# A change to a kernel

A Trainium2 kernel in raw Bass. Each change is traced through the code before it is run; then its result is given, and at the end why.

## The inputs

From the reference program:

~~~python
D_MODEL = 1024
BATCH = 1
SEQ = 512
DEPTH = 1
CHUNK = 64
Q_BLOCK = 128
N_HEADS = 8
HEAD_DIM = 64
ATTN_WIDTH = N_HEADS * 2 * HEAD_DIM
POOL_WINDOWS = (2, 4, 8, 16)
POOL_GROUP = 128
N_POOL_GROUPS = len(POOL_WINDOWS)
POOL_WIDTH = N_POOL_GROUPS * POOL_GROUP
IN_WIDTH = 3 * ATTN_WIDTH + POOL_WIDTH
N_BRANCHES = 2
N_BUCKETS = 32
MAX_DISTANCE = 128
MEM_LEN = 256
X_HEADS = 4
X_HEAD_DIM = D_MODEL // X_HEADS
N_EXPERTS = 32
TOP_K = 4
D_FF = D_MODEL
SWIGLU_ALPHA = 1.702
SWIGLU_LIMIT = 7.0
MOE_BLOCK = 128
EPS = 1e-6
kernel_name = "hybrid_diffattn_pool_moe_chunk_causal"
_drawn_inputs = setup_inputs
def setup_inputs(seed: int = 0) -> dict:
    key = jax.random.key(seed)
    ks = iter(jax.random.split(key, 40))
    L = DEPTH
    f32 = jnp.float32
    def nrm(shape, scale):
        return jax.random.normal(next(ks), shape, f32) * scale
    def gain(shape):
        return 1.0 + nrm(shape, 0.05)
    return {
        "x": nrm((BATCH, SEQ, D_MODEL), 1.0),
        "mem": nrm((BATCH, MEM_LEN, D_MODEL), 1.0),
        "norm_mix_g": gain((L, D_MODEL)),
        "w_in": nrm((L, D_MODEL, IN_WIDTH), D_MODEL ** -0.5),
        "lambda_q1": nrm((L, HEAD_DIM), 0.1),
        "lambda_k1": nrm((L, HEAD_DIM), 0.1),
        "lambda_q2": nrm((L, HEAD_DIM), 0.1),
        "lambda_k2": nrm((L, HEAD_DIM), 0.1),
        "rel_bias": nrm((N_BUCKETS, N_HEADS), 0.5),
        "subln_g": gain((L, 2 * HEAD_DIM)),
        "w_attn_up": nrm((L, ATTN_WIDTH, D_MODEL), ATTN_WIDTH ** -0.5),
        "pool_mix": nrm((L, N_POOL_GROUPS, POOL_GROUP, POOL_GROUP), POOL_GROUP ** -0.5),
        "pool_scale": 1.0 + nrm((L, POOL_WIDTH), 0.1),
        "w_pool_up": nrm((L, POOL_WIDTH, D_MODEL), POOL_WIDTH ** -0.5),
        "w_gate": nrm((L, D_MODEL, N_BRANCHES * D_MODEL), D_MODEL ** -0.5),
        "b_gate": nrm((L, N_BRANCHES * D_MODEL), 0.1),
        "w_out": nrm((L, D_MODEL, D_MODEL), D_MODEL ** -0.5),
        "norm_x_g": gain((L, D_MODEL)),
        "norm_mem_g": gain((L, D_MODEL)),
        "w_xq": nrm((L, D_MODEL, D_MODEL), D_MODEL ** -0.5),
        "w_xkv": nrm((L, D_MODEL, 2 * D_MODEL), D_MODEL ** -0.5),
        "w_xo": nrm((L, D_MODEL, D_MODEL), D_MODEL ** -0.5),
        "norm_ffn_g": gain((L, D_MODEL)),
        "w_router": nrm((L, D_MODEL, N_EXPERTS), D_MODEL ** -0.5),
        "b_router": nrm((L, N_EXPERTS), 0.01),
        "w_gu": nrm((L, N_EXPERTS, D_MODEL, 2 * D_FF), D_MODEL ** -0.5),
        "b_gu": nrm((L, N_EXPERTS, 2 * D_FF), 0.01),
        "w_down": nrm((L, N_EXPERTS, D_FF, D_MODEL), D_FF ** -0.5),
        "b_down": nrm((L, N_EXPERTS, D_MODEL), 0.01),
        "final_norm_g": gain((D_MODEL,)),
    }
def setup_inputs(seed=0):
    import zlib
    import numpy as np
    out = dict(_drawn_inputs(seed))
    spreads = {}
    factors = {'norm_x_g': 4.396, 'b_gu': 8.0, 'b_down': 8.0}
    for name, (base, spread) in spreads.items():
        noise = np.random.default_rng([zlib.crc32(name.encode()), seed]).standard_normal(out[name].shape)
        drawn = base * np.exp(spread * noise) if base else spread * noise
        out[name] = __import__('jax').numpy.asarray(drawn.astype(out[name].dtype))
    for name, factor in factors.items():
        out[name] = (out[name] * factor).astype(out[name].dtype)
    return out
~~~

## The kernel

This version passes the check below. Parts that the changes do not touch are left out, as marked.

~~~python
import math
from contextlib import ExitStack
import concourse.bass as bass
from concourse import mybir
from concourse.alu_op_type import AluOpType as ALU
F32 = mybir.dt.float32
F32R = mybir.dt.float32r
BF16 = mybir.dt.bfloat16
I32 = mybir.dt.int32
U32 = mybir.dt.uint32
ACT = mybir.ActivationFunctionType
AX = mybir.AxisListType
P = 128
D = 1024
KT = D // P
T = 512
TT = T // P
HEADS = 8
HD = 64
WINDOWS = (2, 4, 8, 16)
PAD = 16
CHUNK = 64
MEM = 256
XH = 4
E = 32
TOPK = 4
CAP = 96
EXTRA = T * TOPK // CAP
BLOCKS = E + EXTRA + 1
EPS = 1e-6
LAM_INIT = 0.8 - 0.6 * math.exp(0.0)
RELW = 640
NEG = -1e30
LIMIT = 7.0
ALPHA = 1.702
RING = 4
RAWS = 6
FIRST = 3
QTS = (0, 3, 1, 2)
UW = 2048
KB = 1024
SB0 = 16512
GROUPS = [("u", 1, 2, "dve"), ("q", 1, 2, "act"), ("k", 1, 2, "act"), ("v", 1, 2, "act"),
# ... lines 44 to 50 left out
    def __init__(self, name, c, index, first_unit, units, emptier, order):
        self.name, self.c, self.index = name, c, index
        self.first_unit, self.units = first_unit, units
        self.end_unit = first_unit + units
        self.emptier = emptier
        self.emptied = order + 1
        self.bank = 4 * (index % 2)
def plan_chunks():
    chunks, unit, emptied = [], 0, {"act": 0, "dve": 0, "fill": 0}
    for name, n, units, emptier in GROUPS:
        for _ in range(n):
            c = sum(ch.name == name for ch in chunks)
            chunks.append(Chunk(name, c, len(chunks), unit, units, emptier, emptied[emptier]))
            unit += units
            emptied[emptier] += 1
    return chunks, unit
CHUNKS, DENSE_UNITS = plan_chunks()
assert DENSE_UNITS % RING == 0
OF = {name: [c for c in CHUNKS if c.name == name] for name, *_ in GROUPS}
FILL = OF["q"][1:] + OF["k"][1:] + OF["v"][1:] + OF["g0"]
TILE_MMS = 3 * KT
CHUNK_MMS = 4 * TILE_MMS
STEPS = HEADS * TT
def filled(it):
    if it >= STEPS + 2:
        return CHUNK_MMS * len(FILL)
    return min(17 * max(min(it + 1, 17), 0) + 9 * max(it - 16, 0), CHUNK_MMS * len(FILL))
def unit_filled(u):
    n = u - FILL[0].first_unit
    return CHUNK_MMS * (n // 2) + (3 * TILE_MMS + TILE_MMS // 2 if n % 2 == 0 else CHUNK_MMS)
VEC_ROWS = (("norm_mix_g", 8), ("norm_x_g", 8), ("norm_mem_g", 8), ("norm_ffn_g", 8), ("b_gate", 16),
            ("pool_scale", 4), ("subln_g", 1))
def bucket(rel):
    n = abs(rel)
    large = min(8 + sum(n * n >= 64 * 2 ** j for j in range(1, 9)), 15)
    return (16 if rel > 0 else 0) + (n if n < 8 else large)
def bucket_runs():
    runs = []
    for c in range(RELW):
        b = bucket(c - (T - 1))
        if runs and runs[-1][0] == b:
            runs[-1][2] = c + 1
        else:
            runs.append([b, c, c + 1])
    return runs
BUCKET_RUNS = bucket_runs()
def vec_column(name):
    at = 0
    for n, rows in VEC_ROWS:
        if n == name:
            return at
        at += rows
    raise KeyError(name)
def build(nc, A, out):
    with ExitStack() as ctx:
        def at(name, kb, shape, dt=F32):
            return nc.alloc_sbuf_tensor_at(name, shape, dt, offset=SB0 + int(kb * KB))
        small_at = [204 * KB]
        def small(name, shape, dt=F32):
            size = 4 if dt != BF16 else 2
            for n in shape[1:]:
                size *= n
            here = small_at[0]
            small_at[0] += (size + 31) // 32 * 32
            assert SB0 + small_at[0] <= 229344, name
            return nc.alloc_sbuf_tensor_at(name, shape, dt, offset=SB0 + here)
        def sem(name):
            return ctx.enter_context(nc.semaphore(name))
# ... lines 119 to 123 left out
        hThi = at("hThi", 96, [P, KT, T], F32R)
        hTlo = at("hTlo", 112, [P, KT, T], F32R)
        mergedhi = at("mergedhi", 96, [P, KT, T], F32R)
        mergedlo = at("mergedlo", 112, [P, KT, T], F32R)
        hxThi = at("hxThi", 96, [P, KT, T], F32R)
        hxTlo = at("hxTlo", 112, [P, KT, T], F32R)
# ... lines 130 to 134 left out
        x_raw = at("x_raw", 128, [P, TT, D])
# ... lines 136 to 139 left out
        aThi = at("aThi", 144, [P, HEADS, T], F32R)
        aTlo = at("aTlo", 160, [P, HEADS, T], F32R)
        gate1 = at("gate1", 144, [P, KT, T])
        X = at("X", 160, [P, TT, D])
# ... lines 144 to 189 left out
        stat = small("stat", [P, 5, 4])
# ... lines 191 to 197 left out
        mhalf = small("mhalf", [P, 1])
# ... lines 199 to 201 left out
        def later(name, shape, dt=F32):
            size = 4 if dt != BF16 else 2
            for n in shape[1:]:
                size *= n
            here = late[0]
            late[0] += (size + 31) // 32 * 32
            return nc.alloc_sbuf_tensor_at(name, shape, dt, offset=SB0 + here)
# ... lines 209 to 256 left out
        ps = ctx.enter_context(nc.psum_tensor("ps", [P, 8, 512], F32))
        hf_rows = nc.dram_tensor("hf_rows", [T + CAP, D], F32, kind="Internal").ap()
        slot_table = nc.dram_tensor("slot_table", [CAP * BLOCKS, 2], I32, kind="Internal").ap()
        moe_rows = nc.dram_tensor("moe_rows", [T + CAP, D], F32, kind="Internal").ap()
        bias_rows = nc.dram_tensor("bias_rows", [HEADS, P, RELW], F32, kind="Internal").ap()
        raw_landed = [sem(f"raw_landed{i}") for i in range(RAWS)]
        hi_done, lo_done, unit_used = sem("hi_done"), sem("lo_done"), sem("unit_used")
        act_emptied, dve_emptied = sem("act_emptied"), sem("dve_emptied")
        x_in = [sem(f"x_in{t}") for t in range(TT)]
        vecs_in, lam_in, rel_in, first_in, poolw_in, mem_in, x_again, wr_in = (
            sem(n) for n in ("vecs_in", "lam_in", "rel_in", "first_in", "poolw_in", "mem_in", "x_again", "wr_in"))
        gains_in, braw_in = sem("gains_in"), sem("braw_in")
        const_step, const_ready = sem("const_step"), sem("const_ready")
        chain = sem("chain")
        vec_ps, vec_ready = sem("vec_ps"), sem("vec_ready")
        sq_done, norm_ready, turned, turn_hi, turn_lo = (
            sem(n) for n in ("sq_done", "norm_ready", "turned", "turn_hi", "turn_lo"))
        lam_dots, lam_exp = sem("lam_dots"), sem("lam_exp")
        biasrep_ready, biasrep_out = sem("biasrep_ready"), sem("biasrep_out")
        bias_in, bias_masked = sem("bias_in"), sem("bias_masked")
        pool_ready, pool_ps, mix_ready, mix_hi, mix_lo = (
            sem(n) for n in ("pool_ready", "pool_ps", "mix_ready", "mix_hi", "mix_lo"))
        logits_ps, z_ready, neg_ready, exp_ready, w_ready, wT_ps, wT_ready, av_ps, av_read, asq_ready = (
            sem(n) for n in ("logits_ps", "z_ready", "neg_ready", "exp_ready", "w_ready", "wT_ps", "wT_ready",
                             "av_ps", "av_read", "asq_ready"))
        asum_ready = sem("asum_ready")
        aeps_ready, ascale_ready, aT_ps, aT_hi, aT_lo = (
            sem(n) for n in ("aeps_ready", "ascale_ready", "aT_ps", "aT_hi", "aT_lo"))
        tile_filled, tile_emptied, gate0_ready = sem("tile_filled"), sem("tile_emptied"), sem("gate0_ready")
        rel_negated = sem("rel_negated")
# ... lines 287 to 313 left out
        NORM_X, NORM_MEM, NORM_HX, NORM_FFN, NORM_OUT = range(5)
        SQ_BEFORE = {NORM_X: 0, NORM_MEM: TT, NORM_HX: TT + 2, NORM_FFN: 2 * TT + 2}
        W = {"q": (A["w_in"][0], 0), "k": (A["w_in"][0], D), "v": (A["w_in"][0], 2 * D), "u": (A["w_in"][0], 3 * D),
             "g0": (A["w_gate"][0], 0), "ya": (A["w_attn_up"][0], 0), "g1": (A["w_gate"][0], D),
             "yb": (A["w_pool_up"][0], 0), "xk": (A["w_xkv"][0], 0), "xv": (A["w_xkv"][0], D),
             "out": (A["w_out"][0], 0), "xq": (A["w_xq"][0], 0), "xo": (A["w_xo"][0], 0)}
        UNITS = [(ch, h) for ch in CHUNKS for h in range(ch.units)]
        MAIN, TAIL = DENSE_UNITS - 4, DENSE_UNITS
        def landed(u):
            return 16 * (u // RING + 1)
        def moe_landed(m):
            dense_loads = DENSE_UNITS // RING if m % RAWS < RING else 0
            return 16 * (dense_loads + m // RAWS + 1)
        @block.sync
        def _(sp):
            for t in range(TT):
                sp.dma_start(x_raw[:, t, :], A["x"][0, t * P:(t + 1) * P, :]).then_inc(x_in[t], 16)
            sp.wait_ge(vecs_in, 16 * len(VEC_ROWS))
            def dense_unit(u):
                ch, half = UNITS[u]
                w, col = W[ch.name]
                if u >= RING:
                    sp.wait_ge(lo_done, u - RING + 1)
                src = w[half * 512:half * 512 + 512, col + ch.c * 512:col + ch.c * 512 + 512]
                dst = raw[:, u % RING, :].rearrange("p (k n) -> p k n", k=4)
                sp.dma_start(dst, src.rearrange("(k p) n -> p k n", p=P)).then_inc(raw_landed[u % RING], 16)
            for u in range(DENSE_UNITS):
                dense_unit(u)
            def gate_up_unit(e, k, m, lo_value=None):
                src = A["w_gu"][0][bass.ds(e, 1), k * P:(k + 1) * P, :].rearrange("a p n -> p (a n)")
                if lo_value is not None:
                    sp.wait_ge(lo_done, lo_value)
                sp.dma_start(raws[m % RAWS], src).then_inc(raw_landed[m % RAWS], 16)
            def down_unit(e, j, m, lo_value):
                src = A["w_down"][0][bass.ds(e, 1), 2 * j * P:(2 * j + 2) * P, :].rearrange(
                    "a (k p) n -> p (a k) n", p=P)
                sp.wait_ge(lo_done, lo_value)
                sp.dma_start(raws[m % RAWS].rearrange("p (k n) -> p k n", k=2), src
                             ).then_inc(raw_landed[m % RAWS], 16)
            for k in range(RING):
                gate_up_unit(0, k, k, DENSE_UNITS + k - RING + 1)
            sp.wait_ge(bias3_ready, 1)
            for k in range(RING, RAWS):
                gate_up_unit(0, k, k)
            for k in range(RAWS, KT):
                gate_up_unit(0, k, k, DENSE_UNITS + k - RAWS + 1)
            with sp.Fori(1, E) as i:
                for k in range(KT):
                    gate_up_unit(i, k, k + 8, 12 * i + MAIN + k - RAWS + 1)
                for j in range(4):
                    down_unit(i - 1, j, j + 16, 12 * i + MAIN + 8 + j - RAWS + 1)
            for j in range(4):
                down_unit(E - 1, j, j + 8, 12 * E + MAIN + j - RAWS + 1)
            sp.wait_ge(ctl_ready, 1)
            n_over = sp.value_load(ctl[0:1, EXTRA:EXTRA + 1], min_val=0, max_val=EXTRA)
            with sp.If(n_over > 0):
                with sp.Fori(0, n_over) as n:
                    e = sp.value_load(ctl[0:1, bass.ds(n, 1)], min_val=0, max_val=E - 1)
                    for k in range(KT):
                        gate_up_unit(e, k, k, 12 * n + (TAIL + 12 * E + k - RAWS + 1))
                    for j in range(4):
                        down_unit(e, j, j + 8, 12 * n + (TAIL + 12 * E + 8 + j - RAWS + 1))
            sp.wait_ge(moe_done, 1)
            for t in range(TT):
                sp.dma_start(added[:, t, :], moe_rows[t * P:(t + 1) * P, :]).then_inc(part_in[t], 16)
            for t in range(TT):
                sp.wait_ge(fin_ready, t + 1)
                sp.dma_start(out[0, t * P:(t + 1) * P, :], fin[:, t, :]).then_inc(out_stored, 16)
            sp.wait_ge(out_stored, 16 * TT)
        @block.gpsimd
        def _(pool):
            g = nc.gpsimd
            g.memset(ones[:, :], 1.0).then_inc(const_step, 1)
            g.memset(ident[:, :], 0.0).then_inc(const_step, 1)
            pool.wait_ge(const_step, 2)
            g.affine_select(out=ident[:, :], in_=ident[:, :], compare_op=ALU.not_equal, fill=1.0, base=0,
                            pattern=[[-1, P]], channel_multiplier=1).then_inc(const_ready, 1)
            g.affine_select(out=lower[:, :], in_=ones[:, :], compare_op=ALU.is_gt, fill=0.0, base=0,
                            pattern=[[1, P]], channel_multiplier=-1).then_inc(const_ready, 1)
            pool.dma_start(relrow[:, :, :].rearrange("p b h -> p (b h)"), A["rel_bias"].rearrange(
                "(a b) h -> a (b h)", a=1).broadcast_to([P, E * HEADS])).then_inc(rel_in, 16)
            for n, name in enumerate(("lambda_q1", "lambda_k1", "lambda_q2", "lambda_k2")):
                pool.dma_start(lamrow[:, n, :], A[name][0:1, :].broadcast_to([P, HD])).then_inc(lam_in, 16)
            pool.dma_start(first16[:, :, :].rearrange("p g t -> p (g t)"), A["first_means"].broadcast_to([P, 4 * PAD])
                           ).then_inc(first_in, 16)
            pool.dma_start(poolw[:, :, :], A["pool_mix"][0].rearrange("g c d -> c g d")).then_inc(poolw_in, 16)
            pool.dma_start(wr[:, :, :], A["w_router"][0].rearrange("(k p) e -> p k e", p=P)).then_inc(wr_in, 16)
            pool.wait_ge(rel_in, 16)
            g.tensor_scalar(relrow[:, :, :], relrow[:, :, :], -1.0, None, ALU.mult).then_inc(rel_negated, 1)
            pool.wait_ge(rel_negated, 1)
            for b, c0, c1 in BUCKET_RUNS:
                g.tensor_copy(biasrep[:, :, c0:c1], relrow[:, b, :].unsqueeze(2).broadcast_to([P, HEADS, c1 - c0])
                              ).then_inc(biasrep_ready, 1)
            pool.wait_ge(biasrep_ready, len(BUCKET_RUNS))
            pool.dma_start(bias_rows.rearrange("h p c -> p h c"), biasrep[:, :, :]).then_inc(biasrep_out, 16)
            pool.wait_ge(biasrep_out, 16)
            pool.wait_ge(sq_done, TT)
            def load_bias(h):
                src = bass.AP(tensor=bias_rows.tensor, offset=h * P * RELW + P - 1, ap=[[RELW - 1, P], [1, T]])
                pool.dma_start(relbias[:, h % 2, :], src).then_inc(bias_in, 16)
            def mask_bias(h):
                pool.wait_ge(bias_in, 16 * (h + 1))
                g.memset(relbias[0:CHUNK, h % 2, T - CHUNK:T], -NEG).then_inc(bias_masked, 1)
            g.memset(mhalf[:, :], -0.5).then_inc(const_step, 1)
            pool.wait_ge(const_step, 3)
            load_bias(0)
            mask_bias(0)
            load_bias(1)
            mask_bias(1)
            for st in range(STEPS):
                pool.wait_ge(exp_ready, 2 * st + 2)
                g.tensor_scalar(aeps[:, st:st + 1], att[:, st % 8, 4:5], att[:, st % 8, 4:5], 2 * HD * EPS, ALU.mult,
                                ALU.mult).then_inc(aeps_ready, 1)
                pool.wait_ge(aeps_ready, st + 1)
                pool.wait_ge(asq_ready, st + 1)
                g.tensor_tensor(aeps[:, st:st + 1], aeps[:, st:st + 1], ssa[:, st:st + 1], ALU.add
                                ).then_inc(asum_ready, 1)
# ... lines 431 to 457 left out
            g.memset(mark[:, :], 0.0)
            g.memset(empty[:, :, 1], 0).then_inc(const_step, 1)
            g.iota(empty[:, :, 0], [[0, BLOCKS]], base=T, channel_multiplier=1).then_inc(late_const, 1)
            g.iota(iota_e[:, :], [[1, E]], base=0, channel_multiplier=0,
                   allow_small_or_imprecise_dtypes=True).then_inc(late_const, 1)
            g.iota(over_base[:, :], [[-1, E]], base=E - 1, channel_multiplier=0,
                   allow_small_or_imprecise_dtypes=True).then_inc(late_const, 1)
            g.iota(iota_j[:, :], [[1, EXTRA]], base=0, channel_multiplier=0,
                   allow_small_or_imprecise_dtypes=True).then_inc(late_const, 1)
            g.iota(entry[:, :, 0].rearrange("p (t k) -> p t k", t=TT), [[P, TT], [0, TOPK]], base=0, channel_multiplier=1
                   ).then_inc(late_const, 1)
            g.iota(tokf[:, :], [[P, TT]], base=0, channel_multiplier=1,
                   allow_small_or_imprecise_dtypes=True).then_inc(late_const, 1)
            g.iota(iota_s[:, :], [[1, CAP]], base=0, channel_multiplier=0,
                   allow_small_or_imprecise_dtypes=True).then_inc(late_const, 1)
            g.memset(pick[:, :], 1.0).then_inc(const_step, 1)
            for n in range(3):
                pool.wait_ge(const_step, 5 + n)
                g.affine_select(out=pick[E * n:E * n + E, :], in_=pick[E * n:E * n + E, :], compare_op=ALU.is_equal,
                                fill=0.0, base=0, pattern=[[-1, E]], channel_multiplier=1).then_inc(const_step, 1)
            pool.wait_ge(const_step, 8)
            pool.wait_ge(late_const, 7)
            pool.dma_start(slot_table.rearrange("(s b) a -> s (b a)", b=BLOCKS), empty[:, :, :].rearrange("s b a -> s (b a)")
                           ).then_inc(table_zeroed, 16)
            def gather(block_column, copied, turned_before):
                pool.wait_ge(table_in, 16)
                pool.wait_ge(x_turned, turned_before)
                g.tensor_copy(idx_cur[:, :], slots[:, bass.ds(block_column, 1), 0]).then_inc(idx_copied, 1)
                pool.wait_ge(rows_zeroed, 16 * (TT + 2))
                pool.wait_ge(hf_stored, 16 * TT)
                pool.wait_ge(idx_copied, copied)
                g.indirect_dma_start(out=xg[:, :], out_offset=None, in_=hf_rows,
                                     in_offset=bass.IndirectOffsetOnAxis(ap=idx_cur[:, :], axis=0)
                                     ).then_inc(gathered, 16)
            def select(sel, e, ready, biased=None, used=None):
                pool.wait_ge(const_step, 8)
                if used is not None:
                    pool.wait_ge(biased, used)
                g.tensor_copy(sel[:, 0:CAP], pick[:, bass.ds(e, 1)].broadcast_to([3 * E, CAP])).then_inc(ready, 1)
            def add_rows(block_column, ready, before=None):
                if before is not None:
                    pool.wait_ge(y_added, before)
                g.tensor_copy(ycur[:, :], slots[:, bass.ds(block_column, 1), :].rearrange("s b a -> s (b a)")
                              ).then_inc(ycur_ready, 1)
                pool.wait_ge(rows_zeroed, 16 * (TT + 2))
                pool.wait_ge(y_copied, ready)
                pool.wait_ge(ycur_ready, ready)
                g.tensor_tensor(mark[:, 0:1], ident[0:1, 0:1], ident[0:1, 1:2], ALU.add)
                g.indirect_dma_start(out=moe_rows, out_offset=bass.IndirectOffsetOnAxis(ap=ycur[:, 0:1], axis=0),
                                     in_=ybuf[:, :], in_offset=None, compute_op=ALU.add).then_inc(y_added, 16)
            def gather_first(e):
                pool.wait_ge(first_ready, e + 1)
                g.indirect_dma_start(out=xg[:, :], out_offset=None, in_=hf_rows,
                                     in_offset=bass.IndirectOffsetOnAxis(ap=first_idx[:, e:e + 1], axis=0)
                                     ).then_inc(gathered, 16)
# ... lines 513 to 565 left out
        def _(act):
            s = nc.scalar
            prepared = [0]
            def prep(u):
                act.wait_ge(raw_landed[u % RING], landed(u))
                if u >= RING:
                    act.wait_ge(unit_used, u - RING + 1)
                s.activation(whi[:, u % RING, :], raw[:, u % RING, :], ACT.Copy).then_inc(hi_done, 1)
            def prep_to(end):
                while prepared[0] < min(end, DENSE_UNITS + RING):
                    prep(prepared[0])
                    prepared[0] += 1
            def squares(which, tiles, src, junk):
                for t in tiles:
                    if t > 0:
                        act.wait_ge(sq_done, SQ_BEFORE[which] + t)
                    s.activation(junk, src(t), ACT.Square, accum_out=stat[:, which, t:t + 1]).then_inc(sq_done, 1)
            def turn_evac(turn, base, hi, gcol):
                for k in range(KT):
                    act.wait_ge(turned, KT * turn + k + 1)
                    s.activation(hi[:, k, :], ps[:, (base + k) % 8, :], ACT.Copy, scale=vecT[:, gcol + k:gcol + k + 1]
                                 ).then_inc(turn_hi, 1)
            def read_chunk(ch, tile, last=4, extra=None, held_back=0):
                act.wait_ge(unit_used, ch.end_unit)
                if extra:
                    act.wait_ge(*extra)
                for i in range(last):
                    ins = tile(i, ps[:, ch.bank + i, :])
                ins.then_inc(act_emptied, 1)
                prep_to(ch.end_unit + RING - held_back)
            row = 0
            for name, rows in VEC_ROWS:
                act.dma_start(vecs[row:row + rows, :], A[name][0].rearrange("(r p) -> r p", p=P)).then_inc(vecs_in, 16)
                row += rows
            for t in range(TT):
                act.wait_ge(x_in[t], 16)
                if t > 0:
                    act.wait_ge(sq_done, t)
                s.activation(junk0[:, :], x_raw[:, t, :], ACT.Square, accum_out=stat[:, NORM_X, t:t + 1]
                             ).then_inc(sq_done, 1)
            prep_to(2)
            act.wait_ge(vec_ready, 1)
# ... lines 608 to 632 left out
            def turn_head(h):
                act.wait_ge(aT_ps, h + 1)
                s.activation(aThi[:, h, :], ps[:, 5, :], ACT.Copy, scale=gsub).then_inc(aT_hi, 1)
            read = 0
            for it in range(STEPS + 4):
# ... lines 638 to 687 left out
            def gate1_evac(ch):
                read_chunk(ch, lambda i, b: s.activation(
                    gate1[:, 4 * ch.c + i, :], b, ACT.Sigmoid,
                    bias=vecT[:, bg + 8 + 4 * ch.c + i:bg + 8 + 4 * ch.c + i + 1]))
# ... lines 692 to 719 left out
            def cross_out(h):
                for j in range(2):
                    act.wait_ge(xo_ps, 2 * h + j + 1)
                    s.activation(oThi[:, 2 * h + j, :], ps[:, 4 + j, :], ACT.Copy).then_inc(xo_hi, 1)
# ... lines 724 to 757 left out
            def hi(m, raw_value, used_value):
                act.wait_ge(raw_landed[m % RAWS], raw_value)
                act.wait_ge(unit_used, used_value)
                s.activation(whi[:, m % RING, :], raws[m % RAWS], ACT.Copy).then_inc(hi_done, 1)
            def gate(i1):
                act.wait_ge(glu_ready, i1)
                s.activation(sig[:, :], glu[:, :], ACT.Sigmoid, scale=ALPHA).then_inc(sig_ready, 1)
            def x_part(i1):
                act.wait_ge(x_turned, i1)
                s.activation(xhi[:, :, 0:CAP], ps[:, 6:8, :].rearrange("p b (k n) -> p (b k) n", n=P)[:, :, 0:CAP], ACT.Copy
                             ).then_inc(x_hi, 1)
            def a_part(i1):
                act.wait_ge(a_turned, i1)
                s.activation(ahi[:, :, 0:CAP], ps[:, 6:8, :].rearrange("p b (k n) -> p (b k) n", n=P)[:, :, 0:CAP], ACT.Copy
                             ).then_inc(a_hi, 1)
            def weigh(i1, used_value):
                act.wait_ge(ycur_ready, i1)
                act.wait_ge(unit_used, used_value)
                s.activation(ybuf[:, :], ps[0:CAP, 4:6, :].rearrange("p b n -> p (b n)"), ACT.Copy, scale=ycur[:, 1:2].bitcast(F32)
                             ).then_inc(y_copied, 1)
            U = DENSE_UNITS
# ... lines 779 to 785 left out
            def block(i, last=False):
                for j in range(4, 12):
                    if j == 7:
                        a_part(i + 0)
                    hi(j + 8, 32 * i + (moe_landed(j + 8) - 32), 12 * i + (MAIN + j - RING + 1))
                gate(i + 1)
                x_part(i + 2)
                for j in range(12, 16):
                    if last and j == 13:
                        a_part(i + 1)
                    hi(j + 8, 32 * i + (moe_landed(j + 8) - 32), 12 * i + (MAIN + j - RING + 1))
                weigh(i + 0, 12 * i + (MAIN + 12))
# ... lines 798 to 813 left out
            for t in range(TT):
                act.wait_ge(fin_sq, t + 1)
                if t > 0:
                    act.wait_ge(sq_done, 3 * TT + 2 + t)
                s.activation(junk_out[:, :], X[:, t, :], ACT.Square, accum_out=stat[:, NORM_OUT, t:t + 1]
                             ).then_inc(sq_done, 1)
        @block.vector
        def _(dve):
# ... lines 822 to 824 left out
            def link(ins):
                links[0] += 1
                ins.then_inc(chain, 1)
                dve.wait_ge(chain, links[0])
            def prep_to(end):
                while prepared[0] < min(end, DENSE_UNITS + RING):
                    u = prepared[0]
                    dve.wait_ge(hi_done, u + 1)
                    v_.tensor_tensor(wlo[:, u % RING, :], raw[:, u % RING, :], whi[:, u % RING, :].bitcast(F32),
                                     ALU.subtract).then_inc(lo_done, 1)
                    prepared[0] += 1
            def rstd(sums, width):
                n = sums.shape[-1]
                y, t = newton[:, 0, 0:n], newton[:, 1, 0:n]
                link(v_.tensor_scalar(sums, sums, 1.0 / width, EPS, ALU.mult, ALU.add))
                link(v_.tensor_scalar(y.bitcast(I32), sums.bitcast(I32), -0.5, float(0x5F3759DF), ALU.mult, ALU.add))
                for step in range(3):
                    link(v_.scalar_tensor_tensor(out=t, in0=y, scalar=-0.5, in1=y, op0=ALU.mult, op1=ALU.mult))
                    link(v_.tensor_tensor(t, t, sums, ALU.mult))
                    link(v_.scalar_tensor_tensor(out=sums if step == 2 else y, in0=t, scalar=1.5, in1=y, op0=ALU.add,
                                                 op1=ALU.mult))
            def norm(which, tiles, dst, src):
                dve.wait_ge(sq_done, SQ_BEFORE[which] + tiles[-1] + 1)
                rstd(stat[:, which, tiles[0]:tiles[-1] + 1], D)
                for t in tiles:
                    v_.tensor_scalar(dst(t), src(t), stat[:, which, t:t + 1], None, ALU.mult).then_inc(norm_ready, 1)
            def turn_evac(turn, base, hi, lo, gcol, ks=range(KT)):
                for k in ks:
                    dve.wait_ge(turn_hi, KT * turn + k + 1)
                    v_.scalar_tensor_tensor(out=lo[:, k, :], in0=ps[:, (base + k) % 8, :], scalar=vecT[:, gcol + k:gcol + k + 1],
                                            in1=hi[:, k, :].bitcast(F32), op0=ALU.mult, op1=ALU.subtract
                                            ).then_inc(turn_lo, 1)
            dve.wait_ge(vec_ps, 1)
            link(v_.tensor_copy(vecT[:, :], ps[:, 6, 0:53]))
            sub = vec_column("subln_g")
            v_.tensor_scalar(gsub, vecT[:, sub:sub + 1], (1.0 - LAM_INIT) * math.sqrt(2 * HD), None, ALU.mult
                             ).then_inc(vec_ready, 1)
            norm(NORM_X, range(TT), lambda t: x_raw[:, t, :], lambda t: x_raw[:, t, :])
            prep_to(1)
            turn_evac(0, OF["u"][0].bank, hThi, hTlo, vec_column("norm_mix_g"), range(KT // 2))
            prep_to(2)
            turn_evac(0, OF["u"][0].bank, hThi, hTlo, vec_column("norm_mix_g"), range(KT // 2, KT))
            dve.wait_ge(lam_in, 64)
            for n in range(2):
                ins = v_.tensor_tensor_reduce(lamjunk[:, n, :], lamrow[:, 2 * n, :], lamrow[:, 2 * n + 1, :], 1.0, 0.0,
                                              ALU.mult, ALU.add, lam4[:, n:n + 1])
            ins.then_inc(lam_dots, 1)
            dve.wait_ge(lam_exp, 1)
            link(v_.tensor_tensor(lam4[:, 4:5], lam4[:, 3:4], lam4[:, 2:3], ALU.subtract))
            link(v_.tensor_scalar(lam4[:, 4:5], lam4[:, 4:5], -LAM_INIT, None, ALU.add))
# ... lines 875 to 912 left out
            def turn_head(h):
                dve.wait_ge(aT_hi, h + 1)
                v_.scalar_tensor_tensor(out=aTlo[:, h, :], in0=ps[:, 5, :], scalar=gsub,
                                        in1=aThi[:, h, :].bitcast(F32), op0=ALU.mult, op1=ALU.subtract
                                        ).then_inc(aT_lo, 1)
            for it in range(STEPS + 4):
                if it < STEPS:
# ... lines 920 to 935 left out
                if 0 <= st < STEPS:
# ... lines 937 to 943 left out
                    v_.scalar_tensor_tensor(out=wts[:, b, 0:n], in0=zexp[:, b, 1, 0:n], scalar=att[:, a, 7:8],
                                            in1=zexp[:, b, 0, 0:n], op0=ALU.mult, op1=ALU.add).then_inc(w_ready, 1)
                if it % TT == 1 and it > 2 * TT:
                    turn_head(it // TT - 2)
# ... lines 948 to 974 left out
            for ch in OF["yb"]:
# ... lines 976 to 983 left out
                for i in range(4):
                    k = 4 * ch.c + i
                    v_.tensor_tensor(branch[:, k, :], branch[:, k, :], gate1[:, k, :], ALU.add).then_inc(merged_f, 1)
            for k in range(KT):
                dve.wait_ge(merged_h, k + 1)
# ... lines 989 to 992 left out
            def residual(half, ch, first_done, count):
                if half == 0:
                    dve.wait_ge(first_done, count)
                else:
                    dve.wait_ge(unit_used, ch.end_unit)
                for i in range(2):
                    x = X[:, 2 * half + i, :]
                    ins = v_.tensor_tensor(x, ps[:, ch.bank + 2 * i:ch.bank + 2 * i + 2, :].rearrange(
                        "p b n -> p (b n)"), x, ALU.add)
                ins.then_inc(dve_emptied, 1)
# ... lines 1003 to 1009 left out
            def cross_out(h):
                for j in range(2):
                    dve.wait_ge(xo_hi, 2 * h + j + 1)
                    v_.tensor_tensor(oTlo[:, 2 * h + j, :], ps[:, 4 + j, :], oThi[:, 2 * h + j, :].bitcast(F32),
                                     ALU.subtract).then_inc(xo_lo, 1)
# ... lines 1015 to 1038 left out
            for half in range(2):
                residual(half, OF["xo"][half], xo_first, 1)
                dve.wait_ge(sq_done, SQ_BEFORE[NORM_FFN] + 2 * half + 2)
                rstd(stat[:, NORM_FFN, 2 * half:2 * half + 2], D)
                for t in (2 * half, 2 * half + 1):
# ... lines 1044 to 1048 left out
            def lo(m, hi_value):
                dve.wait_ge(hi_done, hi_value)
                v_.tensor_tensor(wlo[:, m % RING, :], raws[m % RAWS], whi[:, m % RING, :].bitcast(F32),
                                 ALU.subtract).then_inc(lo_done, 1)
            def x_part(i1):
                dve.wait_ge(x_hi, i1)
                v_.tensor_tensor(xlo[:, :, 0:CAP], ps[:, 6:8, :].rearrange("p b (k n) -> p (b k) n", n=P)[:, :, 0:CAP],
                                 xhi[:, :, 0:CAP].bitcast(F32), ALU.subtract).then_inc(x_ready, 1)
            def a_part(i1):
                dve.wait_ge(a_hi, i1)
                v_.tensor_tensor(alo[:, :, 0:CAP], ps[:, 6:8, :].rearrange("p b (k n) -> p (b k) n", n=P)[:, :, 0:CAP],
                                 ahi[:, :, 0:CAP].bitcast(F32), ALU.subtract).then_inc(a_ready, 1)
# ... lines 1061 to 1103 left out
            def first_index(e, bank):
                dve.wait_ge(first_ps, e + 1)
                v_.tensor_copy(first_idx[:, e:e + 1], ps[0:CAP, bank, 0:1]).then_inc(first_ready, 1)
# ... lines 1107 to 1159 left out
            U = DENSE_UNITS
# ... lines 1161 to 1164 left out
            def block(i, last=False):
                for j in range(4, 12):
                    if j == 7:
                        a_part(i + 0)
                    lo(j + 8, 12 * i + (MAIN + j + 1))
                gate(i + 1, 12 * i + (MAIN + 8))
                x_part(i + 2)
                for j in range(12, 16):
                    if last and j == 13:
                        a_part(i + 1)
                    lo(j + 8, 12 * i + (MAIN + j + 1))
# ... lines 1176 to 1188 left out
            for t in range(TT):
                dve.wait_ge(part_in[t], 16)
                v_.tensor_tensor(X[:, t, :], X[:, t, :], added[:, t, :], ALU.add).then_inc(fin_sq, 1)
            for t in range(0, TT, 2):
                dve.wait_ge(sq_done, 3 * TT + 2 + t + 2)
                rstd(stat[:, NORM_OUT, t:t + 2], D)
                for tt in (t, t + 1):
# ... lines 1196 to 1199 left out
        def _(pe):
            t_ = nc.tensor
            def split_product(dst, first, second, start, stop):
                t_.matmul(dst, first[0], second[0], start=start, stop=False)
                t_.matmul(dst, first[0], second[1], start=False, stop=False)
                return t_.matmul(dst, first[1], second[0], start=False, stop=stop)
            def free_banks(ch):
                if ch.name == "ya":
                    pe.wait_ge(av_read, STEPS)
                    pe.wait_ge(tile_emptied, 4 * len(FILL))
                elif ch.index >= 2:
                    old = CHUNKS[ch.index - 2]
                    pe.wait_ge(act_emptied if old.emptier == "act" else dve_emptied, old.emptied)
            def dense(ch, act_hi, act_lo, feature_major, ready=None, n=T, tiles=4):
                free_banks(ch)
                kts = 4 * ch.units
                for half in range(ch.units):
                    u = ch.first_unit + half
                    if ready:
                        pe.wait_ge(ready[0], ready[1][half])
                    pe.wait_ge(lo_done, u + 1)
                    for kk in range(4):
                        k = 4 * half + kk
                        for i in range(tiles):
                            if feature_major:
                                col = kk * 512 + i * P
                                first = (whi[:, u % RING, col:col + P], wlo[:, u % RING, col:col + P])
                                second = (act_hi[:, k, 0:n], act_lo[:, k, 0:n])
                                dst = ps[:, ch.bank + i, 0:n]
                            else:
                                first = (act_hi[:, k, i * P:(i + 1) * P], act_lo[:, k, i * P:(i + 1) * P])
                                second = (whi[:, u % RING, kk * 512:kk * 512 + 512],
                                          wlo[:, u % RING, kk * 512:kk * 512 + 512])
                                dst = ps[:, ch.bank + i, :]
                            mm = split_product(dst, first, second, k == 0, k == kts - 1)
                    mm.then_inc(unit_used, 1)
            def dense_by_tokens(chunks, act_hi, act_lo, first_done):
                for half, ch in enumerate(chunks):
# ... lines 1238 to 1253 left out
                    if half == 0:
                        mm.then_inc(first_done, 1)
            def turn(base, src, ready, before, done, second=None):
                for pair in range(2):
                    for k0 in (0, KT // 2):
                        if pair == 0 and k0 and second is not None:
                            pe.wait_ge(*second)
                        for t in (2 * pair, 2 * pair + 1):
                            pe.wait_ge(ready, before + t + 1)
                            for k in range(k0, k0 + KT // 2):
                                tr = t_.transpose(ps[:, (base + k) % 8, t * P:(t + 1) * P],
                                                  src[t][:, k * P:(k + 1) * P], ident[:, :])
                                if t == TT - 1:
                                    tr.then_inc(done, 1)
            pe.wait_ge(const_ready, 2)
            pe.wait_ge(vecs_in, 16 * len(VEC_ROWS))
            t_.transpose(ps[:, 6, 0:53], vecs[:, :], ident[0:53, 0:53]).then_inc(vec_ps, 1)
            pe.wait_ge(vec_ready, 1)
            turn(OF["u"][0].bank, [x_raw[:, t, :] for t in range(TT)], norm_ready, 0, turned)
            halves = (KT // 2, KT)
            dense(OF["u"][0], hThi, hTlo, True, (turn_lo, halves))
            dense(OF["q"][0], hThi, hTlo, True)
            dense(OF["k"][0], hThi, hTlo, True)
            dense(OF["v"][0], hThi, hTlo, False)
            pe.wait_ge(poolw_in, 16)
            pe.wait_ge(pool_ready, 4)
            free_banks(OF["pm"][0])
            for g in range(4):
                t_.matmul(ps[:, OF["pm"][0].bank + g, :], poolw[:, g, :], mixT[:, g, :], start=True, stop=True
                          ).then_inc(pool_ps, 1)
            pe.wait_ge(act_emptied, OF["v"][0].emptied)
            pe.wait_ge(dve_emptied, OF["pm"][0].emptied)
            def fill():
# ... lines 1287 to 1318 left out
            def fill_to(count):
                while issued[0] < count:
                    next(filler)
                    issued[0] += 1
            def logits(st):
                h, qt = st // TT, QTS[st % TT]
                n = P * (qt + 1)
                if st >= 1:
                    pe.wait_ge(z_ready, 2 * st)
                if st == HEADS // 2 * TT:
                    pe.wait_ge(tile_emptied, 8)
                for m in range(2):
                    mm = t_.matmul(ps[:, m, 0:n], qa[m * HD:(m + 1) * HD, h, qt * P:(qt + 1) * P],
                                   kT[m * HD:(m + 1) * HD, h, 0:n], start=True, stop=True)
                mm.then_inc(logits_ps, 1)
            logits(0)
            def turn_head(h):
                pe.wait_ge(av_read, TT * (h + 1))
                if h >= 1:
                    pe.wait_ge(aT_lo, h)
                for q in range(TT):
                    tr = t_.transpose(ps[:, 5, q * P:(q + 1) * P], qa[:, h, q * P:(q + 1) * P], ident[:, :])
                tr.then_inc(aT_ps, 1)
# ... lines 1342 to 1364 left out
                    if st == HEADS // 2 * TT:
                        pe.wait_ge(tile_emptied, 12)
                    qt = QTS[st % TT]
                    for kb in range(qt + 1):
                        mm = t_.matmul(ps[:, 3 + st % 2, 0:P], wtsT[:, st % 2, kb, :], v[:, h, kb, :],
                                       start=kb == 0, stop=kb == qt)
                    mm.then_inc(av_ps, 1)
                if it < STEPS:
                    fill_to(filled(it))
            fill_to(filled(STEPS + 2))
            turn_head(HEADS - 1)
            for ch in OF["ya"]:
                dense(ch, aThi, aTlo, True, (aT_lo, (4, 8)))
            dense(OF["g1"][0], hThi, hTlo, True)
            mt = OF["mt"][0]
            free_banks(mt)
            for t in range(MEM // P):
                pe.wait_ge(norm_ready, TT + t + 1)
                for k in range(KT):
                    tr = t_.transpose(ps[:, mt.bank + k // 2, k % 2 * MEM + t * P:k % 2 * MEM + (t + 1) * P],
                                      mem_raw[:, t, k * P:(k + 1) * P], ident[:, :])
                    if t == MEM // P - 1:
                        tr.then_inc(turned, 1)
            dense(OF["g1"][1], hThi, hTlo, True)
            pe.wait_ge(mix_lo, 4)
            for ch in OF["yb"]:
                dense(ch, mixhi, mixlo, True)
            for ch in OF["xk"]:
                dense(ch, mThi, mTlo, True, n=MEM)
            for ch in OF["xv"]:
                dense(ch, mThi, mTlo, False, tiles=MEM // P)
            pe.wait_ge(merged_l, KT)
            dense_by_tokens(OF["out"], mergedhi, mergedlo, out_first)
            pe.wait_ge(dve_emptied, OF["out"][0].emptied)
            turn(OF["xq"][0].bank, [xn[:, t, :] for t in range(TT)], norm_ready, TT + MEM // P, turned, (dve_emptied, OF["out"][1].emptied))
            for ch in OF["xq"]:
                dense(ch, hxThi, hxTlo, True, (turn_lo, (KT + KT // 2, 2 * KT)))
            pe.wait_ge(act_emptied, OF["xq"][-1].emptied)
            def cross_logits(st):
                h, qt = st // TT, st % TT
                if st >= 2:
                    pe.wait_ge(xexp, st - 1)
                for j in range(2):
                    mm = t_.matmul(ps[:, st % 2, 0:MEM], qxT[:, 2 * h + j, qt * P:(qt + 1) * P], kxT[:, 2 * h + j, :],
                                   start=j == 0, stop=j == 1)
                mm.then_inc(xl_ps, 1)
            cross_logits(0)
            for it in range(XH * TT + 2):
                if it + 1 < XH * TT:
# ... lines 1414 to 1440 left out
            ROUTER, TURNED = OF["xo"][0].bank, OF["xo"][0].bank + 1
# ... lines 1442 to 1455 left out
            def first_slots(e, bank):
                for t in range(TT):
                    pe.wait_ge(first_sel_ready, TT * e + t + 1)
                    mm = t_.matmul(ps[0:CAP, bank, 0:1], first_sel[:, e, t, :], tokf[:, t:t + 1], start=t == 0,
                                   stop=t == TT - 1)
                mm.then_inc(first_ps, 1)
# ... lines 1462 to 1468 left out
            def turn_x(i1, free=None):
                pe.wait_ge(gathered, 16 * i1)
                if free is not None:
                    pe.wait_ge(a_ready, free)
                for k in range(KT):
                    tr = t_.transpose(ps[:, 6 + k // 4, k % 4 * P:k % 4 * P + CAP], xg[:, k * P:(k + 1) * P],
                                      ident[0:CAP, 0:CAP])
                tr.then_inc(x_turned, 1)
            def turn_a(i1, free):
                pe.wait_ge(hid_ready, i1)
                pe.wait_ge(x_ready, free)
                for k in range(KT):
                    tr = t_.transpose(ps[:, 6 + k // 4, k % 4 * P:k % 4 * P + CAP], hid[:, k * P:(k + 1) * P],
                                      ident[0:CAP, 0:CAP])
                tr.then_inc(a_turned, 1)
# ... lines 1484 to 1520 left out
            U = DENSE_UNITS
# ... lines 1522 to 1537 left out
INPUTS = ["x", "mem", "norm_mix_g", "w_in", "lambda_q1", "lambda_k1", "lambda_q2", "lambda_k2", "rel_bias",
# ... lines 1539 to 1541 left out
def shape_constants(np):
    means = np.array([[1.0 / min(t + 1, w) for w in WINDOWS for t in range(PAD)]], np.float32)
    return {"first_means": means}
def kernel(**inputs):
# ... lines 1546 to 1550 left out
    for name, a in list(((n, inputs[n]) for n in INPUTS)) + list(shape_constants(np).items()):
        a = np.ascontiguousarray(a)
        arrays[f"in_{name}"] = a
        handles[name] = nc.dram_tensor(f"in_{name}", a.shape, mybir.dt.from_np(a.dtype), kind="ExternalInput").ap()
    out = nc.dram_tensor("out", (1, T, D), F32, kind="ExternalOutput").ap()
# ... lines 1556 to 1559 left out
~~~

## The check

Each version is built for the chip and then run in the instruction-level simulator with its race detector on. The run must end, and the outputs must be finite and agree with the reference within bounds. A version can fail by a data race, a semaphore race, a deadlock, NaN or inf, wrong values, a read of memory that it has not written, or a refusal by the build. The simulator fills memory that was never written with NaN and refuses most reads of bytes that still belong to an earlier tile. The race detector takes semaphore waits and drains, with what follows from them, as order. Queue order serves between TensorE's matmuls and transposes, except in the row-tile case below; on another engine it does not order a compute instruction's write after an earlier compute instruction's read, whatever the distance. It also counts as data races, when nothing orders them, two engines on one PSUM bank and 32-partition quadrant, reads included; two matmuls from different row tiles of one tiling mode into one bank and quadrant; and two Pool instructions in which different Q7 cores both read or both write the same 16 partitions, the cores being counted from each operand's start partition. A wait on an engine's compute instruction covers its earlier compute instructions. Most reads of SBUF or PSUM bytes last written under another tensor's name are refused, padding included.

## Change 1, to the kernel above

~~~diff
--- before.py
+++ after.py
@@ -1215,11 +1215,11 @@
                 kts = 4 * ch.units
                 for half in range(ch.units):
                     u = ch.first_unit + half
-                    if ready:
-                        pe.wait_ge(ready[0], ready[1][half])
                     pe.wait_ge(lo_done, u + 1)
                     for kk in range(4):
                         k = 4 * half + kk
+                        if ready:
+                            pe.wait_ge(ready[0], ready[1] + k + 1)
                         for i in range(tiles):
                             if feature_major:
                                 col = kk * 512 + i * P
@@ -1270,8 +1270,7 @@
             t_.transpose(ps[:, 6, 0:53], vecs[:, :], ident[0:53, 0:53]).then_inc(vec_ps, 1)
             pe.wait_ge(vec_ready, 1)
             turn(OF["u"][0].bank, [x_raw[:, t, :] for t in range(TT)], norm_ready, 0, turned)
-            halves = (KT // 2, KT)
-            dense(OF["u"][0], hThi, hTlo, True, (turn_lo, halves))
+            dense(OF["u"][0], hThi, hTlo, True, (turn_lo, 0))
             dense(OF["q"][0], hThi, hTlo, True)
             dense(OF["k"][0], hThi, hTlo, True)
             dense(OF["v"][0], hThi, hTlo, False)
@@ -1374,7 +1373,7 @@
             fill_to(filled(STEPS + 2))
             turn_head(HEADS - 1)
             for ch in OF["ya"]:
-                dense(ch, aThi, aTlo, True, (aT_lo, (4, 8)))
+                dense(ch, aThi, aTlo, True, (aT_lo, 0))
             dense(OF["g1"][0], hThi, hTlo, True)
             mt = OF["mt"][0]
             free_banks(mt)
@@ -1398,7 +1397,7 @@
             pe.wait_ge(dve_emptied, OF["out"][0].emptied)
             turn(OF["xq"][0].bank, [xn[:, t, :] for t in range(TT)], norm_ready, TT + MEM // P, turned, (dve_emptied, OF["out"][1].emptied))
             for ch in OF["xq"]:
-                dense(ch, hxThi, hxTlo, True, (turn_lo, (KT + KT // 2, 2 * KT)))
+                dense(ch, hxThi, hxTlo, True, (turn_lo, KT))
             pe.wait_ge(act_emptied, OF["xq"][-1].emptied)
             def cross_logits(st):
                 h, qt = st // TT, st % TT
~~~

### Trace

1. Hunks in order.
 - `dense`: the per-half wait `ready[1][half]` goes. Inside `for kk`, a wait for `ready[1] + k + 1` comes in, after `pe.wait_ge(lo_done, u + 1)`. It touches the semaphores `turn_lo` and `aT_lo`, and the order of writes to `ps[:, ch.bank + i]`.
 - `u` call: thresholds on `turn_lo` go from (4, 8) to 1..8. Buffers are hThi/hTlo.
 - `ya` calls: `aT_lo` goes from (4, 8) to 1..8. Buffers are aThi/aTlo.
 - `xq` calls: `turn_lo` goes from (12, 16) to 9..16. Buffers are hxThi/hxTlo.

2. Are the operands ready? `turn_evac` on DVE increments `turn_lo` once per k after writing `lo[:, k, :]`, having waited for `turn_hi >= KT * turn + k + 1`. For turn 0, k=0 reads hThi/hTlo[:, 0] after value 1, k=3 after 4, k=7 after 8. Each plane the matmul reads is written by then, hi included through the DVE wait. For hx the values are 9..16, and `KT + k + 1` agrees. For `ya`, `turn_head(h)` increments `aT_lo` to h+1 and plane k is head k, so k+1 agrees. Operand reads are covered.

3. Can the new waits hang? The DVE order is `norm`, `prep_to(1)`, evacuation of k=0..3, `prep_to(2)`, evacuation of k=4..7. None of these printed evacuations waits on the u matmuls. `prep_to(2)` waits on `hi_done` 2, and ACT prepares unit 1 without a `unit_used` wait, since u < RING. The PE waits are monotone: `lo_done` 1, `turn_lo` 1..4, `lo_done` 2, `turn_lo` 5..8. No cycle appears here.

4. What else did the old threshold 4 order? `dense` writes more than it reads by k: for each kk, `for i in range(tiles)` writes `ps[:, ch.bank + i, 0:n]`, four banks. Chunk u is the first in GROUPS, so index 0 and `bank = 4 * (0 % 2)` = 0. Its first trip, k=0, writes banks 0, 1, 2 and 3 with start=True.

5. Who holds those banks? `turn(OF["u"][0].bank, ...)` puts transposes in `ps[:, (base + k) % 8, ...]`, so feature block k sits in bank k, banks 0..7. The DVE evacuation reads `in0=ps[:, (base + k) % 8, :]` for k = 0, 1, 2, 3. Under the old code, `turn_lo >= 4` meant the DVE reads of banks 0..3 were complete, and ACT's too through `turn_hi`. Banks 4..7 are not written by chunk u, so the second half needed no more.

6. Replay with the new code. The DVE finishes k=0 and `turn_lo` becomes 1. `lo_done` is already 1, because `prep_to(1)` precedes the evacuation. PE passes `turn_lo >= 1` and runs the three products for i=0 into bank 0, which is free. It then runs i=1 into bank 1, i=2 into bank 2 and i=3 into bank 3, with no further wait until k=1. The DVE reads of bank 1 (k=1), bank 2 and bank 3 come after increment 1, and nothing orders them against these writes.

7. Does another wait close this? `free_banks(ch)` does nothing for u: its name is not "ya" and its index is below 2. `lo_done` 1 predates k=0 on the DVE. `turn_hi` is not waited on by PE here. The conflict is therefore unordered, PE writing and DVE reading the same bank and all four quadrants. The Trainium skill's PSUM page says a matmul write against a VectorE read of one bank and quadrant at once is a collision and needs a semaphore guard by bank. If PE wins, hTlo and possibly hThi planes 1..3 would also be built from partial products.

8. `xq`: same shape. `turn(OF["xq"][0].bank, ...)` places block k in bank (base+k)%8, and the chunk writes base..base+3 at k=0 after only `turn_lo >= 9`. Blocks 1..3 are still being read, so it repeats the fault later. Second chunk: the first has already waited for 16, so it is clean.

9. `ya`: the head turns use bank 5. The passing code could start ya[0] with head 7 still in bank 5, as it waited only for 4, so its banks must be 0..3. ya[1] starts after 8 was waited for. PE's `turn_head(7)` already waited for `aT_lo` 7, so values 1..7 hold at once, and only k=7 really waits. This hunk closes.

10. Weighing: operands, counts and progress hold. The first fault met is in chunk u: bank 1..3 writes unordered against the DVE evacuation, present on every schedule because no wait connects them. Wrong values might follow, but the race detector would report first. The forecast is a data race on PSUM at the first dense chunk.

Verdict before the run: it fails with a data race (chance of passing: 3 in 100).

### Result

The version failed with a data race.

~~~text
PsumBankConflict: PSUM bank conflict (core 0): PE WRITE(ps) and the earlier Activation READ(ps) both use PSUM bank 1, partitions 0-31, and nothing orders them: the earlier instruction is Activation instruction #15 and engine PE is only synchronized with Activation instructions through #14.
Prior Instruction I-1204 : ACT Activation wait:S[turned]>=2 out=[dt.float32r@hThi_54_set+512:[[4096, 128], [1, 512]]] in=[dt.float32@ps_set+512:[[4096, 128], [1, 512]], 0, dt.float32@vecT_120_set+1:[[53, 128], [1, 1]], 0] func=ActivationFunctionType.Copy  update:S[turn_hi]++1
Current Instruction I-3780 :  PE Matmult out=[dt.float32@ps_set+512:[[4096, 128], [1, 512]]] in=[dt.float32r@hThi_54_set:[[4096, 128], [1, 512]], dt.float32r@whi_52_set+128:[[8192, 128], [1, 128]]] start_tensor_calc=True stop_tensor_calc=False tile_size=(128, 128) tile_position=(0, 0) 
~~~

## Trying a fix

Step 6 found it: I-3780 is the k=0, i=1 matmul into bank 1, and I-1204 is ACT's k=1 read, #15, against PE's knowledge through #14. The repair restores value 4 before k=0; the shared line cures xq too.

~~~diff
--- before.py
+++ after.py
@@ -1220,5 +1220,5 @@
                         k = 4 * half + kk
                         if ready:
-                            pe.wait_ge(ready[0], ready[1] + k + 1)
+                            pe.wait_ge(ready[0], ready[1] + max(k + 1, KT // 2))
                         for i in range(tiles):
                             if feature_major:
~~~

The thresholds become 4, 4, 4, 4, 5, 6, 7, 8 above each base. Value 4 covers the reads of the four banks that `u` and `xq[0]` write, ACT's through `turn_hi`; later planes keep their own waits. `xq[1]` starts after 16. No wait exceeds the passing version's at the same point, so a new deadlock is unlikely. The remaining risk is the left-out `xq` evacuation, whose order is only likely the same. Chance of passing: 94 in 100.

The patched version passed the check.

The run confirms that value 4 before `k=0` closes the race at chunk `u`; the patched version was not run on a chip. The patch cures the fault. It gives up the finer waits for planes 0 to 2, hence the early start of the first half, and keeps them for planes 3 to 7. That "the shared line cures xq too" was tested by no run alone and rests partly on left-out lines, as the forecast admits for the evacuation.

## Why change 1 failed

The deciding rule is the checker's: two engines on one PSUM bank and 32-partition quadrant need an order, reads included. Before the change, the wait `pe.wait_ge(ready[0], ready[1][half])` with `halves = (KT // 2, KT)` stood ahead of every write of the half and supplied it.

A chip would be at risk too (not run): a matmul winning the race would also overwrite blocks not yet evacuated.

The trace in hindsight. The forecast was right. Steps 4 to 6 decided it, and they hold. Step 10 expects the conflict with "the DVE evacuation"; the pair reported is PE against ACT, from the same missing order, which step 5 had covered with "ACT's too through `turn_hi`". Step 8's second fault, at `xq`, rests partly on left-out DVE lines, since a `lo_done` wait might cover it, and no run shows it; the patched version waits for 12 there before its first write. Step 9's "its banks must be 0..3" is inferred, because the full `GROUPS` list is left out. The result settles that no other wait covers chunk `u`.

To carry over. When a wait is split into finer steps per operand, check what it also guarded on the output side: here one k step writes four PSUM banks, and other engines may still be reading the earlier contents of three of them.
